# A change to a kernel

A Trainium2 kernel in raw Bass. Each change is traced through the code before it is run; then its result is given, and at the end why.

## The inputs

From the reference program:

~~~python
D_MODEL = 1024
BATCH = 1
SEQ = 512
DEPTH = 2
HEAD_DIM = 64
SB_HEADS = 4
MLA_HEADS = 4
RWKV_HEADS = 8
SB_WIDTH = SB_HEADS * HEAD_DIM
MLA_WIDTH = MLA_HEADS * HEAD_DIM
RWKV_WIDTH = RWKV_HEADS * HEAD_DIM
MIX_WIDTH = SB_WIDTH + MLA_WIDTH + RWKV_WIDTH
MLA_Q_LORA = 192
MLA_KV_LORA = 128
MLA_NOPE_DIM = 64
MLA_ROPE_DIM = 32
MLA_V_DIM = HEAD_DIM
ROPE_THETA = 10000.0
RWKV_DECAY_LORA = 64
RWKV_AAA_LORA = 64
RWKV_GATE_LORA = 128
RWKV_GN_EPS = 64e-5
SB_COLS = 3 * SB_WIDTH
MLA_COLS = MLA_Q_LORA + MLA_KV_LORA + MLA_ROPE_DIM
RWKV_COLS = 3 * RWKV_WIDTH + RWKV_DECAY_LORA + RWKV_AAA_LORA + RWKV_GATE_LORA
IN_COLS = SB_COLS + MLA_COLS + RWKV_COLS
D_FF = 2816
CONV_WIDTH = 3
Q_BLOCK = 128
LN_EPS = 1e-5
RMS_EPS = 1e-6
DEEPNORM_ALPHA = (2 * DEPTH) ** 0.25
DEEPNORM_BETA = (8 * DEPTH) ** -0.25
N_MIXERS = 2
N_LAYERS_A = (DEPTH + N_MIXERS - 1) // N_MIXERS
N_LAYERS_B = DEPTH // N_MIXERS
LRU_WIDTH = D_MODEL
LRU_HEADS = 4
CONV_WIDTH_2 = 4
LRU_C = 8.0
def setup_inputs(seed=0):
    out = dict(first_inputs(seed))
    for name, value in second_inputs(seed + 1).items():
        if name != "x":
            out[name + "_2"] = value
    return out
def setup_inputs(seed=0):
    import zlib
    import numpy as np
    out = dict(_drawn_inputs(seed))
    spreads = {}
    factors = {'mla_q_norm': 8.0,
     'mla_kv_norm': 8.0,
     'rwkv_w2': 8.0,
     'rwkv_a0': 7.211,
     'rwkv_k_k': 5.611,
     'rwkv_k_a': 4.78,
     'rwkv_gn_g': 8.0,
     'rwkv_gn_b': 8.0,
     'ffn_conv_b': 8.0,
     'norm_mix_g_2': 3.414,
     'lru_b_y_2': 8.0,
     'lru_b_in_2': 5.911,
     'lru_conv_b_2': 5.516,
     'lru_b_a_2': 8.0,
     'lru_b_x_2': 8.0,
     'lru_b_out_2': 22.199,
     'norm_ffn_g_2': 3.641,
     'pool_scale_2': 4.137}
    for name, (base, spread) in spreads.items():
        noise = np.random.default_rng([zlib.crc32(name.encode()), seed]).standard_normal(out[name].shape)
        drawn = base * np.exp(spread * noise) if base else spread * noise
        out[name] = __import__('jax').numpy.asarray(drawn.astype(out[name].dtype))
    for name, factor in factors.items():
        out[name] = (out[name] * factor).astype(out[name].dtype)
    return out
~~~

## The kernel

This version passes the check below. Parts that the changes do not touch are left out, as marked.

~~~python
from contextlib import ExitStack, contextmanager
import numpy as np
import concourse.bass as bass
from concourse import mybir
F32 = mybir.dt.float32
F32R = mybir.dt.float32r
I32 = mybir.dt.int32
ALU = mybir.AluOpType
ACT = mybir.ActivationFunctionType
AX_X = mybir.AxisListType.X
P = 128
S = 512
D = 1024
KT = D // P
CHUNK = KT * P
BLOCKS = S // P
DEPTH = 2
HD = 64
F1, F2 = 2816, 4096
GROUPS1 = (8, 8, 6)
GROUPS2 = F2 // P // 8
POOL_WINDOWS = (2, 4, 8, 16)
ALPHA = (2 * DEPTH) ** 0.25
SB_SCALE = HD ** -0.5
MLA_SCALE = (64 + 32) ** -0.5
DECAY = float(np.exp(-0.5))
LN_EPS, RMS_EPS, GN_EPS = 1e-5, 1e-6, 64e-5
NEG = -1e30
LEVELS = (1, 2, 4, 8, 16, 32)
C_WAG, C_KRV = 0, 2
C_SB, C_MLA = 14, 20
C_UP, C_LORA = 23, 25
C_WO = 26
C_FFN = []
# ... lines 35 to 38 left out
LC = _s
SPECIAL1 = (C_UP, C_UP + 1, C_LORA)
C_Y, C_IN, C_AX, C_OUT, C_F0 = 0, 8, 16, 20, 28
C_POOL = C_F0 + 16 * GROUPS2
# ... lines 43 to 45 left out
CHUNKS = DEPTH * LC + LC2
def uses_before(s, special):
    return sum(1 for c in range(s % 2, s, 2) if c not in special)
USES1 = [uses_before(LC + p, SPECIAL1) for p in range(2)]
class Place:
    def __init__(self, pair0, use0, special):
        self.pair0, self.use0, self.special = pair0, use0, special
    def chunk(self, s, i=0):
        return self.pair0 * 2 + s + i * 2
    def landed(self, s, i=0):
        return (self.pair0 + s // 2 + i + 1) * 16
    def use(self, s, i=0):
        return self.use0[s % 2] + uses_before(s, self.special) + i
def place1(layer):
    return Place(layer * (LC // 2), [layer * USES1[0], layer * USES1[1]], SPECIAL1)
PLACE2 = Place(DEPTH * LC // 2, [DEPTH * USES1[0], DEPTH * USES1[1]], SPECIAL2)
LAYER_VECS = [("mu", 14), ("w0", 4), ("a0", 4), ("k_k", 4), ("k_a", 4), ("r_k", 4), ("gn_g", 4),
# ... lines 63 to 68 left out
def columns(vecs):
    at, out = 0, {}
    for name, n in vecs:
        out[name] = at
        at += n
    return out, at
V1, NV1 = columns(LAYER_VECS)
V2, NV2 = columns(VECS2)
CONSTS = [("ident", 128), ("neg_sb", 128), ("neg_mla", 128), ("upper", 128), ("lower", 128),
          ("upper_incl", 128), ("heads", 128), ("ones", 128), ("lev_x", 6 * 128),
          ("lev_xt", 6 * 128), ("rope", S), ("chunk_mask", S), ("pool_fix", 64)]
VC, NVC = columns(CONSTS)
# ... lines 81 to 84 left out
    def put(name, a, n=0):
        c[:, VC[name] + n:VC[name] + n + a.shape[1]] = a
# ... lines 87 to 95 left out
        low = (i // (2 * b) == j // (2 * b)) & (i // b % 2 == 1) & (j // b % 2 == 0)
# ... lines 97 to 106 left out
    for g, win in enumerate(POOL_WINDOWS):
# ... lines 108 to 110 left out
PER = {"layer": 130, "pool": 99}
class Chain:
    def __init__(self, eng, sem, apart=None):
        self.eng, self.sem, self.base, self.n, self.apart = eng, sem, 0, 0, apart
    def __call__(self, ins):
        ins.then_inc(self.sem, 1)
        self.n += 1
        wait = self.apart or type(self.eng).wait_ge
        wait(self.eng, self.sem, self.base + self.n)
    @contextmanager
    def loop(self, count, calls):
        base, n = self.base, self.n
        with self.eng.Fori(0, count) as i:
            self.base, self.n = base + n + i * calls, 0
            yield i
            assert self.n == calls, f"{self.n} calls in the loop's body, {calls} given"
        self.base, self.n = base, n + count * calls
def build(nc, x_in, stream, mod_stream, vecs1, vecs2, consts, out):
    ctx = ExitStack()
    with ctx:
        top = [nc.sbuf_usable_end - nc.sbuf_bytes_remaining + 63]
        top[0] -= top[0] % 64
        limit = nc.sbuf_usable_end
        def at(name, shape, offset, dt=F32):
            size = 4 * int(np.prod(shape[1:]))
            assert offset + size <= limit, (name, offset, size, limit)
            return nc.alloc_sbuf_tensor_at(name, shape, dt, offset=offset)
        def sb(name, shape, dt=F32):
            t = at(name, shape, top[0], dt)
            top[0] += (4 * int(np.prod(shape[1:])) + 31) // 32 * 32
            return t
        x = sb("x", [P, KT, S])
        xh = sb("xh", [P, KT, S], F32R)
        xl = sb("xl", [P, KT, S], F32R)
# ... lines 145 to 156 left out
        krv_at = top[0]
# ... lines 158 to 161 left out
        nt = at("nt", [P, 2, S], krv_at + 12288)
# ... lines 163 to 168 left out
            def __init__(self, start):
                self.at = start
            def __call__(self, name, shape, dt=F32):
                t = at(name, shape, self.at, dt)
                self.at += (4 * int(np.prod(shape[1:])) + 31) // 32 * 32
                return t
        rg = Region(r0)
# ... lines 176 to 189 left out
        rg = Region(at0)
# ... lines 191 to 195 left out
        rg = Region(r0)
# ... lines 197 to 206 left out
        rg = Region(dead0)
# ... lines 208 to 214 left out
        rg = Region(state_at)
# ... lines 216 to 221 left out
        rg = Region(state_at)
        yc = rg("yc", [P, 2, S])
        ysq = rg("ysq", [P, 2, S])
        rg = Region(r0)
        hidh = rg("hidh", [P, 8, S], F32R)
        hidl = rg("hidl", [P, 8, S], F32R)
        hf = rg("hf", [P, 2, S])
        ua = rg("ua", [P, S + 4])
        cv = rg("cv", [P, S])
        gel = rg("gel", [P, S])
        mraw = rg("mraw", [P, 2, KT, P])
        mred = rg("mred", [P, 2, P])
        blk2_at = rg.at
        gate = rg("gate", [P, 8, S])
        rg2 = Region(krv_at + 16384)
        gx = rg2("gx", [P, 2, S])
        ga = rg2("ga", [P, 2, S])
        xc = rg("xc", [P, 8, S])
        rg = Region(blk2_at)
        hp = rg("hp", [P, S + 16])
        cs = rg("cs", [P, S + 16])
        dbank = [ctx.enter_context(nc.psum_tensor(f"dense{i}", [P, S], F32)) for i in range(2)]
        aux = [ctx.enter_context(nc.psum_tensor(f"aux{i}", [P, S], F32)) for i in range(6)]
        def sem(name):
            return ctx.enter_context(nc.semaphore(name))
        def const(name, rows=slice(0, P), n=None, off=0):
            n = n if n is not None else dict(CONSTS)[name]
            return cst[rows, VC[name] + off:VC[name] + off + n]
        def vec(name, t, rows=slice(0, P)):
            return pv[rows, bass.ds(V1[name] + t, 1)]
        def vec2(name, t):
            return pv2[:, bass.ds(V2[name] + t, 1)]
# ... lines 254 to 265 left out
        xh_ready, xl_ready = sem("xh_ready"), sem("xl_ready")
# ... lines 267 to 270 left out
        n_mul, n_aff = sem("n_mul"), sem("n_aff")
# ... lines 272 to 296 left out
            sem("gm_pe"), sem("yc_ready"), sem("ysq_ready"), sem("gv_pe"), sem("gvar_ready"),
            sem("gsd_ready"))
        gn_mul, gn_aff, yf_ready = sem("gn_mul"), sem("gn_aff"), sem("yf_ready")
        ua_zero, ua_ready, conv_done, gel_ready = (sem("ua_zero"), sem("ua_ready"),
                                                   sem("conv_done"), sem("gel_ready"))
        hf_ready, hidh_ready, hidl_ready = sem("hf_ready"), sem("hidh_ready"), sem("hidl_ready")
        lam_a, lam_d, fold_ready = sem("lam_a"), sem("lam_d"), sem("fold_ready")
        xc_ready, ax_pe, ax_read, a_ready = (sem("xc_ready"), sem("ax_pe"), sem("ax_read"),
                                             sem("a_ready"))
        th_ready, m2_ready, m_ready, h_ready = (sem("th_ready"), sem("m2_ready"), sem("m_ready"),
                                                sem("h_ready"))
        y_add, relu_ready, pooled_ready, x_start = (sem("y_add"), sem("relu_ready"),
                                                    sem("pooled_ready"), sem("x_start"))
        out_tile, out_done = sem("out_tile"), sem("out_done")
        UNITS = [(kind, pair, i, e) for kind in ("sb", "mla") for pair in range(2)
                 for i in range(BLOCKS) for e in range(2)]
        NU = len(UNITS)
        MODS = 24
        HATS = {"A": kk, "B": aa, "K": krv[:, 0:4], "R": krv[:, 4:8], "V": krv[:, 8:12]}
        def heads4(a):
            return a.unsqueeze(1).to_broadcast([P, 4, P])
        def mask(name, n=0):
            return heads4(const(name, n=P, off=n * P))
        def bank4(b):
            return b[:].rearrange("q (h t) -> q h t", h=4)
        def wait_apart(eng, sem, value):
            eng.wait_ge(sem, value)
            eng.nop(nofuse=True)
# ... lines 325 to 333 left out
            def load(n, slot):
                sp.wait_ge(lo_done, n - 1)
                sp.dma_start(raw[:, slot, :], stream[n]).then_inc(w_landed[slot], 16)
            def load_mod(m, slot):
                sp.wait_ge(mod_red, m + 1)
                sp.dma_start(mraw[:, slot], mod_stream[m]).then_inc(mod_landed[slot], 16)
# ... lines 340 to 363 left out
        def _(pe):
            def split_product(o, w, w_rows, k_rhs, first, last):
                (slot, cols), (h, l) = w, k_rhs
                a = wh[w_rows, slot].rearrange("p k m -> p (k m)")[:, cols:cols + P]
                b = wl[w_rows, slot].rearrange("p k m -> p (k m)")[:, cols:cols + P]
                pe.matmul(o, a, h, start=first, stop=False)
                pe.matmul(o, a, l, start=False, stop=False)
                return pe.matmul(o, b, h, start=False, stop=last)
            def dense(pl, s, i, h, l, tiles=KT, tile_sem=None, tile_at=0):
                slot = s % 2
                pe.wait_ge(lo_done, pl.chunk(s, i) + 1)
                pe.wait_ge(bank_free[slot], pl.use(s, i))
                for k in range(tiles):
                    if tile_sem is not None:
                        pe.wait_ge(tile_sem, tile_at + k + 1)
                    m = split_product(dbank[slot][:], (slot, k * P), slice(0, P),
                                      (h[:, k, :], l[:, k, :]), k == 0, k == tiles - 1)
                m.then_inc(pe_chunk, 1)
            def section(pl, s, count, h, l, tiles=KT, tile_sem=None, tile_at=0, extra=None,
                        late=None):
                for j in range(2):
# ... lines 385 to 409 left out
            def latent(L, pl):
# ... lines 411 to 431 left out
                for p in range(2):
                    split_product(aux[4 + p][:], (s0, 512 + p * P), slice(0, P),
                                  (xh[:, 6, :], xl[:, 6, :]), True, True).then_inc(up_pe, 1)
                ukv_h = wh[:, s0].rearrange("p k m -> p (k m)")[:, 768:1024]
                ukv_l = wl[:, s0].rearrange("p k m -> p (k m)")[:, 768:1024]
# ... lines 437 to 463 left out
                def turn(u):
                    i = UNITS[u][2]
                    pe.wait_ge(w_ready, L * NU + u + 1)
                    if u >= 2:
                        pe.wait_ge(wT_ready, L * NU + u - 1)
                    for j in range(i + 1):
                        m = pe.transpose(aux[2 + u % 2][:, j * P:(j + 1) * P],
                                         wts[:, u % 2, j * P:(j + 1) * P], const("ident"))
                    m.then_inc(t_ready, 1)
# ... lines 473 to 647 left out
                def mod_sum(m0):
                    def one(i, j):
                        m = m0 + i * 2 + j
                        pe.wait_ge(mod_red, L * 2 * MODS + m + 3)
                        pe.matmul(aux[0][:, bass.ds(m, 1)], mred[:, j, :], const("ones", n=1),
                                  start=True, stop=True).then_inc(mod_pe, 1)
                    return one
# ... lines 655 to 682 left out
            def ffn2(c0, xl_at, hid_at):
                section(pl, c0, 8, xh, xl, tile_sem=xl_ready, tile_at=xl_at)
                section(pl, c0 + 8, 8, hidh, hidl, tile_sem=hidl_ready, tile_at=hid_at)
                with pe.Fori(1, GROUPS2) as g:
                    pg = Place(pl.pair0 + g * 8, [pl.use0[0] + g * 8, pl.use0[1] + g * 8],
                               pl.special)
                    with pe.Fori(0, 4) as i:
                        for j in range(2):
                            dense(pg, c0 + j, i, xh, xl)
                    for j in range(2):
                        dense(pg, c0 + 8 + j, 0, hidh, hidl, 8,
                              hidl_ready if j == 0 else None, hid_at + g * 8)
                    with pe.Fori(1, 4) as i:
                        for j in range(2):
                            dense(pg, c0 + 8 + j, i, hidh, hidl)
# ... lines 698 to 714 left out
        def _(act):
            chain = Chain(act, act_chain)
            def prepare(pl, s, i=0, lead=False):
                slot = s % 2
                act.wait_ge(w_landed[slot], pl.landed(s, i))
                if not lead:
                    act.wait_ge(pe_chunk, pl.chunk(s, i) - 1)
                act.activation(wh[:, slot].rearrange("p k m -> p (k m)"), raw[:, slot, :],
                               ACT.Copy).then_inc(hi_done, 1)
            def done(pl, s, i=0, more=True):
                if more:
                    prepare(pl, s + 2, i)
                else:
                    act.wait_ge(pe_chunk, pl.chunk(s, i) + 1)
            def squares(pl, k, s, m, i=0, j=0):
                act.wait_ge(bank_free[s % 2], pl.use(s, i) + 1)
                act.wait_ge(sums_tile, 8 * k + m + 1)
                act.activation(sq[:, j, :], x[:, m, :], ACT.Square).then_inc(sq_ready, 1)
            def norm_stats(k):
                act.wait_ge(var_ready, k + 1)
                act.activation(stat[:, 2, 0:4], stat[:, 2, 0:4], ACT.Sqrt).then_inc(sd_ready, 1)
            def split_hi(dst, src):
                act.activation(dst, src, ACT.Copy).then_inc(xh_ready, 1)
            def layer_norm(k, g, b, xk):
                norm_stats(k)
                for m in range(KT):
                    act.wait_ge(n_mul, 8 * k + m + 1)
                    act.activation(x[:, m, :], nt[:, m % 2, :], ACT.Identity,
                                   scale=vec(g, m), bias=vec(b, m)).then_inc(n_aff, 1)
                    act.wait_ge(n_aff, 8 * k + m + 1)
                    split_hi(xh[:, m, :], x[:, m, :])
# ... lines 746 to 758 left out
                def keep_own(s, i, dst, col):
                    done(pl, s, i)
                    act.activation(dst, dbank[s % 2][:], ACT.Copy,
                                   scale=one_minus[:, bass.ds(col, 1)]).then_inc(shift_a, 1)
# ... lines 763 to 822 left out
                def turned(u):
                    n = (UNITS[u][2] + 1) * P
                    act.wait_ge(t_ready, L * NU + u + 1)
                    if u >= 2:
                        act.wait_ge(av_done, L * NU + u - 1)
                    act.activation(wT[:, u % 2, 0:n], aux[2 + u % 2][:, 0:n], ACT.Copy)\
                       .then_inc(wT_ready, 1)
                def pair_out(q):
                    act.wait_ge(av_done, L * NU + 8 * q + 8)
                    act.activation(xh[:, q, :], aux[4 + q % 2][:], ACT.Copy)\
                       .then_inc(mixh_ready, 1)
# ... lines 834 to 873 left out
            def stage_block(b, names):
                for name in names:
                    a = act.activation(stage[:, "ABKRV".index(name)],
                                       HATS[name][:, :, bass.ts(b, P)], ACT.Copy)
                a.then_inc(stage_ready, 1)
# ... lines 879 to 906 left out
            def group_norm(L):
                for q in range(2):
# ... lines 909 to 918 left out
                    act.wait_ge(gsd_ready, L * 6 + 3 * q + 2)
                    act.activation(ysq[:], ysq[:], ACT.Exp, scale=-0.5).then_inc(gsd_ready, 1)
                    for r in range(2):
                        p = 2 * q + r
# ... lines 923 to 931 left out
            def hidden_hi(ready, value, slot_i, j):
                act.wait_ge(ready, value)
                act.activation(hidh[:, slot_i, :], hf[:, j, :], ACT.Copy).then_inc(hidh_ready, 1)
            with act.Fori(0, DEPTH) as L:
                pl = place1(L)
# ... lines 937 to 973 left out
            H0 = DEPTH * 22
            act.wait_ge(n_aff, 32)
            def squares_now(k):
                for m in range(KT):
                    act.wait_ge(sums_tile, 8 * k + m + 1)
                    act.activation(sq[:, m % 2, :], x[:, m, :], ACT.Square).then_inc(sq_ready, 1)
            def modulated(k, scale, bias, hi=True):
                act.wait_ge(fold_ready, 1)
                norm_stats(k)
                for m in range(KT):
                    act.wait_ge(n_mul, 8 * k + m + 1)
                    act.activation(nt[:, m % 2, :], nt[:, m % 2, :], ACT.Identity,
                                   scale=scale(m), bias=bias(m)).then_inc(n_aff, 1)
                    if hi:
                        act.wait_ge(n_aff, 8 * k + m + 1)
                        split_hi(xh[:, m, :], nt[:, m % 2, :])
            squares_now(4)
# ... lines 991 to 997 left out
            with act.Fori(0, 4) as i:
                for j in range(2):
                    m = i * 2 + j
                    done(pl, C_IN + j, i)
                    act.wait_ge(xc_ready, m)
                    act.wait_ge(ua_zero, DEPTH + 1)
                    act.activation(ua[:, 3:S + 3], dbank[j][:], ACT.Identity,
                                   bias=vec2("b_in", m)).then_inc(bank_free[j], 1)
                    act.wait_ge(xc_ready, m + 1)
                    act.activation(hidh[:, m, :], xc[:, m, :], ACT.Copy).then_inc(hidh_ready, 1)
            for h in range(4):
                done(pl, C_AX + h)
                if h:
                    act.wait_ge(h_ready, 2 * h)
                for t in range(2):
                    act.activation(ga[:, t, :], aux[t][:], ACT.Sigmoid,
                                   bias=vec2("b_a", 2 * h + t)).then_inc(ax_read, 1)
                for t in range(2):
                    act.activation(gx[:, t, :], aux[2 + t][:], ACT.Sigmoid,
                                   bias=vec2("b_x", 2 * h + t)).then_inc(ax_read, 1)
                act.wait_ge(ax_read, 4 * h + 4)
                for t in range(2):
                    act.activation((gel if t == 0 else cv)[:], ga[:, t, :], ACT.Tanh,
                                   scale=small[:, 7, 2 * h + t:2 * h + t + 1])\
                       .then_inc(th_ready, 1)
                for t in range(2):
                    act.activation(ga[:, t, :], ga[:, t, :], ACT.Exp,
                                   scale=small[:, 6, 2 * h + t:2 * h + t + 1])\
                       .then_inc(a_ready, 1)
                for t in range(2):
                    act.wait_ge(m2_ready, 2 * h + t + 1)
                    b = (gel if t == 0 else cv)[:]
                    act.activation(b, b, ACT.Sqrt, scale=2.0).then_inc(m_ready, 1)
                for t in range(2):
                    act.wait_ge(h_ready, 2 * h + t + 1)
                    split_hi(xh[:, 2 * h + t, :], xc[:, 2 * h + t, :])
            def gated_add(s, i, m, j, scale, bias, k):
                done(pl, s, i)
                act.activation(nt[:, j, :], dbank[j][:], ACT.Identity, scale=scale(m),
                               bias=bias(m)).then_inc(bank_free[j], 1)
            with act.Fori(0, 4) as i:
                for j in range(2):
                    m = i * 2 + j
                    gated_add(C_OUT + j, i, m, j, lambda m: mod[:, 0, bass.ds(16 + m, 1)],
                              lambda m: small[:, 8, bass.ds(m, 1)], 5)
                    act.wait_ge(y_add, m + 1)
                    act.wait_ge(sums_tile, 8 * 5 + m + 1)
                    act.activation(sq[:, j, :], x[:, m, :], ACT.Square).then_inc(sq_ready, 1)
            def ffn2(c0, k, lay, hid0, last):
                modulated(k, lambda m: small[:, 5 if lay == 0 else 10, m:m + 1],
                          lambda m: mod[:, lay, 24 + m:25 + m])
                def group(pg, h0, stats, end):
                    with act.Fori(0, 4) as i:
                        for j in range(2):
                            done(pg, c0 + j, i)
                            t = h0 + i * 2 + j
                            act.wait_ge(hf_ready, t)
                            act.activation(gel[:], dbank[j][:], ACT.Relu)\
                               .then_inc(bank_free[j], 1)
                            hidden_hi(hf_ready, t + 1, i * 2 + j, j)
                    def down(i, more):
                        for j in range(2):
                            done(pg, c0 + 8 + j, i, more)
                            if stats:
                                squares(pg, k + 1, c0 + 8 + j, i * 2 + j, i, j)
                    with act.Fori(0, 3) as i:
                        down(i, True)
                    down(3, not end)
                with act.Fori(0, GROUPS2 - 1) as g:
                    group(Place(pl.pair0 + g * 8, [pl.use0[0] + g * 8, pl.use0[1] + g * 8],
                                pl.special), hid0 + g * 8, False, False)
                g = GROUPS2 - 1
                group(Place(pl.pair0 + g * 8, [u + g * 8 for u in pl.use0], pl.special),
                      hid0 + g * 8, True, last)
            ffn2(C_F0, 5, 0, 0, False)
            norm_stats(6)
            for m in range(KT):
                act.wait_ge(n_mul, 8 * 6 + m + 1)
                act.activation(nt[:, m % 2, :], nt[:, m % 2, :], ACT.Identity,
                               scale=small[:, 9, m:m + 1], bias=mod[:, 1, m:m + 1])\
                   .then_inc(n_aff, 1)
                act.wait_ge(pooled_ready, m + 1)
                split_hi(xh[:, m, :], hp[:, 0:S])
            for c in range(2):
                done(pl, C_POOL + c)
                for o in range(4):
                    m = 4 * c + o
                    if m >= 2:
                        act.wait_ge(y_add, 8 + m - 1)
                    act.activation(nt[:, o % 2, :], aux[o][:], ACT.Copy,
                                   scale=small[:, 11, m:m + 1]).then_inc(ax_read, 1)
                    act.wait_ge(y_add, 8 + m + 1)
                    act.wait_ge(sums_tile, 8 * 7 + m + 1)
                    act.activation(sq[:, o % 2, :], x[:, m, :], ACT.Square).then_inc(sq_ready, 1)
            ffn2(C_F1, 7, 1, 32, True)
            norm_stats(8)
            for m in range(KT):
                act.wait_ge(n_mul, 8 * 8 + m + 1)
                act.activation(x[:, m, :], nt[:, m % 2, :], ACT.Copy,
                               scale=vec2("final_g", m)).then_inc(out_tile, 1)
        @block.vector
        def _(dve):
            chain = Chain(dve, dve_chain)
            tt, stt, ts = dve.tensor_tensor, dve.scalar_tensor_tensor, dve.tensor_scalar
            MUL, ADD, SUB = ALU.mult, ALU.add, ALU.subtract
            def prepare(n, slot):
                dve.wait_ge(hi_done, n + 1)
                tt(wl[:, slot].rearrange("p k m -> p (k m)"), raw[:, slot, :],
                   wh[:, slot].rearrange("p k m -> p (k m)").bitcast(F32), SUB)\
                    .then_inc(lo_done, 1)
            def done(pl, s, i=0, more=True):
                n = pl.chunk(s, i)
                if more:
                    prepare(n + 2, s % 2)
                dve.wait_ge(pe_chunk, n + 1)
            def low(dst, src, hi, ready):
                tt(dst, src, hi.bitcast(F32), SUB).then_inc(ready, 1)
            def norm_scale(k, centred, eps):
                dve.wait_ge(sums_pe, k + 1)
                mean, ex2, var, inv = stat[:, 0, 0:4], stat[:, 0, 4:8], stat[:, 1, 0:4], \
                    stat[:, 2, 0:4]
                if centred:
                    chain(ts(stat[:, 0, :], aux[4][:, 0:8], 1.0 / D, None, MUL))
                    chain(stt(var, mean, -1.0, mean, MUL, MUL))
                    chain(tt(var, var, ex2, ADD))
                    ts(inv, var, 0.0, eps, ALU.max, ADD).then_inc(var_ready, 1)
                else:
                    ts(inv, aux[4][:, 4:8], 1.0 / D, eps, MUL, ADD).then_inc(var_ready, 1)
                dve.wait_ge(sd_ready, k + 1)
                if centred:
                    chain(dve.reciprocal(inv, inv))
                    stt(stat[:, 3, 0:4], mean, -1.0, inv, MUL, MUL).then_inc(stat_ready, 1)
                else:
                    dve.reciprocal(inv, inv).then_inc(stat_ready, 1)
                dve.wait_ge(rows_pe, k + 1)
            def normal(m, centred):
                if centred:
                    chain(tt(nt[:, m % 2, :], x[:, m, :], aux[4][:], MUL))
                    tt(nt[:, m % 2, :], nt[:, m % 2, :], aux[5][:], ADD).then_inc(n_mul, 1)
                else:
                    tt(nt[:, m % 2, :], x[:, m, :], aux[4][:], MUL).then_inc(n_mul, 1)
            def norm_tiles(centred, xh_at, source):
                normal(0, centred)
                for m in range(KT):
                    if m + 1 < KT:
                        if m and not centred:
                            dve.wait_ge(xl_ready, xh_at + m)
                        normal(m + 1, centred)
                    dve.wait_ge(xh_ready, xh_at + m + 1)
                    low(xl[:, m, :], source(m), xh[:, m, :], xl_ready)
            dve.wait_ge(in_landed, 48)
            for m in range(KT):
                dve.wait_ge(xh_ready, m + 1)
                low(xl[:, m, :], x[:, m, :], xh[:, m, :], xl_ready)
            for n in range(2):
# ... lines 1153 to 1163 left out
                def add_previous(s, i, dst, col, k):
                    prepare(pl.chunk(s, i) + 2, s % 2)
                    dve.wait_ge(shift_a, L * 14 + k + 1)
                    stt(dst[:, 1:S] if not callable(dst) else dst(), dbank[s % 2][:, 0:S - 1],
                        vec("mu", col), dst[:, 1:S] if not callable(dst) else dst(), MUL, ADD)\
                        .then_inc(bank_free[s % 2], 1)
# ... lines 1170 to 1177 left out
            def rope(dst, swapped, plain, c):
                tt(rope_t[64:96, 0, :], swapped, const("rope", slice(96, 128)), MUL)
                c(tt(rope_t[64:96, 1, :], plain, const("rope", slice(64, 96)), MUL))
                return tt(dst, rope_t[64:96, 0, :], rope_t[64:96, 1, :], ADD)
            def latent(L, pl):
# ... lines 1183 to 1187 left out
                ts(crs[:, 0, :], aux[0][:], 1.0 / 192, RMS_EPS, MUL, ADD)
                ts(crs[:, 1, :], aux[1][:], 1.0 / 128, RMS_EPS, MUL, ADD).then_inc(c_var, 1)
                dve.wait_ge(c_sd, L * 2 + 2)
                stt(cq[:, 0, :], cq[:, 0, :], vec("q_norm", 0), crs[:, 0, :], MUL, MUL)\
# ... lines 1192 to 1210 left out
                def row_max(u):
                    kind, pair, i, e = UNITS[u]
                    if kind == "sb":
                        return
                    b = u % 2
                    dve.wait_ge(z_ready, L * NU + u + 1)
                    dve.wait_ge(w_act, L * NU + u - 1)
                    chain(dve.reduce_max(small[:, 12, b:b + 1], aux[b][:, 0:(i + 1) * P], AX_X))
                    ts(small[:, 2, b:b + 1], small[:, 12, b:b + 1], -MLA_SCALE, None, MUL)\
                        .then_inc(mx_ready, 1)
# ... lines 1221 to 1236 left out
                def pair_out(q):
                    dve.wait_ge(mixh_ready, L * 8 + q + 1)
                    low(xl[:, q, :], aux[4 + q % 2][:], xh[:, q, :], mixl_ready)
# ... lines 1240 to 1353 left out
            def residual(pl, s, i, m, alpha):
                if alpha:
                    stt(x[:, m, :], x[:, m, :], ALPHA, dbank[s % 2][:], MUL, ADD)\
                        .then_inc(bank_free[s % 2], 1)
                else:
                    tt(x[:, m, :], x[:, m, :], dbank[s % 2][:], ADD)\
                        .then_inc(bank_free[s % 2], 1)
            with chain.loop(DEPTH, PER["layer"]) as L:
# ... lines 1362 to 1376 left out
                for g, tiles in enumerate(GROUPS1):
                    up, down = C_FFN[g]
                    def mod_times_cond(off, i, j):
                        if g == 2:
                            return
                        pairs = L * MODS + (g * MODS + off) // 2 + i
                        dve.wait_ge(mod_landed[j], (pairs + 1) * 16)
                        tt(mraw[:, j], mraw[:, j], cond[:].unsqueeze(2)
                           .to_broadcast([P, KT, P]), MUL).then_inc(mod_mul, 1)
                    with chain.loop(tiles, 2) as i:
                        t = L * 22 + 8 * g + i
# ... lines 1388 to 1398 left out
                        dve.wait_ge(gel_ready, t + 1)
                        tt(hf[:, 0, :], gel[:], dbank[1][:], MUL).then_inc(bank_free[1], 1)
                        dve.wait_ge(hidh_ready, t + 1)
                        low(hidl[:, i, :], hf[:, 0, :], hidh[:, i, :], hidl_ready)
# ... lines 1403 to 1414 left out
            dve.wait_ge(mod_out, DEPTH)
            def fold(dst, l, at, gain):
                return stt(small[:, dst, :], mod[:, l, at:at + 8], 1.0, gain, ADD, MUL)
            def gain(name, l):
                return pv2[:, V2[name] + 8 * l:V2[name] + 8 * l + 8]
# ... lines 1420 to 1431 left out
            with chain.loop(4, 6) as i:
                for j in range(2):
# ... lines 1434 to 1437 left out
                             MUL, ADD))
                    chain(stt(xc[:, m, :], ua[:, 2:S + 2], vec2("conv2", m), xc[:, m, :],
                              MUL, ADD))
                    chain(stt(xc[:, m, :], ua[:, 1:S + 1], vec2("conv1", m), xc[:, m, :],
                              MUL, ADD))
                    stt(xc[:, m, :], ua[:, 0:S], vec2("conv0", m), xc[:, m, :], MUL, ADD)\
                        .then_inc(xc_ready, 1)
                    dve.wait_ge(hidh_ready, H0 + m + 1)
                    low(hidl[:, m, :], xc[:, m, :], hidh[:, m, :], hidl_ready)
            for h in range(4):
                done(pl, C_AX + h)
                dve.wait_ge(ax_read, 4 * h + 4)
                dve.wait_ge(xc_ready, 2 * h + 2)
                buf = (gel[:], cv[:])
                for t in range(2):
                    tt(gx[:, t, :], gx[:, t, :], xc[:, 2 * h + t, :], MUL)
                for t in range(2):
                    dve.wait_ge(th_ready, 2 * h + t + 1)
                    chain(ts(nt[:, t, :], buf[t], 1.0, None, ADD))
                    chain(dve.reciprocal(nt[:, t, :], nt[:, t, :]))
                    tt(buf[t], buf[t], nt[:, t, :], MUL).then_inc(m2_ready, 1)
                for t in range(2):
                    dve.wait_ge(m_ready, 2 * h + t + 1)
                    dve.wait_ge(a_ready, 2 * h + t + 1)
                    m = 2 * h + t
                    chain(tt(gx[:, t, :], gx[:, t, :], buf[t], MUL))
                    chain(dve.tensor_tensor_scan(xc[:, m, :], ga[:, t, :], gx[:, t, :], 0.0,
                                                 MUL, ADD))
                    tt(xc[:, m, :], xc[:, m, :], gate[:, m, :], MUL).then_inc(h_ready, 1)
                for t in range(2):
                    m = 2 * h + t
                    dve.wait_ge(xh_ready, 48 + m + 1)
                    low(xl[:, m, :], xc[:, m, :], xh[:, m, :], xl_ready)
            with dve.Fori(0, 4) as i:
                for j in range(2):
                    m = i * 2 + j
                    done(pl, C_OUT + j, i)
                    dve.wait_ge(bank_free[j], pl.use(C_OUT + j, i) + 1)
                    tt(x[:, m, :], x[:, m, :], nt[:, j, :], ADD).then_inc(y_add, 1)
            def ffn2(c0, k, lay, xh_at, hid0, hidh0, last):
                norm_scale(k, False, RMS_EPS)
                norm_tiles(False, xh_at, lambda m: nt[:, m % 2, :])
                def group(pg, h0, end):
                    with dve.Fori(0, 4) as i:
                        for j in range(2):
                            t = h0 + i * 2 + j
                            done(pg, c0 + j, i)
                            dve.wait_ge(bank_free[j], pg.use(c0 + j, i) + 1)
                            tt(hf[:, j, :], gel[:], gel[:], MUL).then_inc(hf_ready, 1)
                            dve.wait_ge(hidh_ready, t + hidh0 + 1)
                            low(hidl[:, i * 2 + j, :], hf[:, j, :], hidh[:, i * 2 + j, :],
                                hidl_ready)
                    def down(i, more):
                        for j in range(2):
                            m = i * 2 + j
                            done(pg, c0 + 8 + j, i, more)
                            stt(x[:, m, :], dbank[j][:], mod[:, lay, bass.ds(40 + m, 1)],
                                x[:, m, :], MUL, ADD).then_inc(bank_free[j], 1)
                    with dve.Fori(0, 3) as i:
                        down(i, True)
                    down(3, not end)
                with dve.Fori(0, GROUPS2 - 1) as g:
                    group(Place(pl.pair0 + g * 8, [pl.use0[0] + g * 8, pl.use0[1] + g * 8],
                                pl.special), hid0 + g * 8, False)
                g = GROUPS2 - 1
                group(Place(pl.pair0 + g * 8, [u + g * 8 for u in pl.use0], pl.special),
                      hid0 + g * 8, last)
            ffn2(C_F0, 5, 0, 56, 0, H0 + 8, False)
            norm_scale(6, False, RMS_EPS)
            chain(dve.memset(cs[:, 0:16], 0.0))
            normal(0, False)
            for m in range(KT):
                win = POOL_WINDOWS[m // 2]
                if m + 1 < KT:
                    normal(m + 1, False)
                dve.wait_ge(n_aff, 8 * 6 + m + 1)
                h = nt[:, m % 2, :]
                chain(dve.tensor_tensor_scan(cs[:, 16:S + 16],
                                             const("ones", n=1).to_broadcast([P, S]), h, 0.0,
                                             MUL, ADD))
                chain(tt(hp[:, 0:S], cs[:, 16:S + 16], cs[:, 16 - win:S + 16 - win], SUB))
                chain(tt(hp[:, 0:16], hp[:, 0:16],
                         const("pool_fix", n=16, off=16 * (m // 2)), MUL))
                stt(hp[:, 0:S], hp[:, 0:S], 1.0 / win, h, MUL, SUB).then_inc(pooled_ready, 1)
                dve.wait_ge(xh_ready, 64 + m + 1)
                low(xl[:, m, :], hp[:, 0:S], xh[:, m, :], xl_ready)
            for c in range(2):
                done(pl, C_POOL + c)
                for o in range(4):
                    m = 4 * c + o
                    dve.wait_ge(ax_read, 16 + m + 1)
                    tt(x[:, m, :], x[:, m, :], nt[:, o % 2, :], ADD).then_inc(y_add, 1)
            ffn2(C_F1, 7, 1, 72, 32, H0 + 8, True)
            norm_scale(8, False, RMS_EPS)
            for m in range(KT):
# ... lines 1533 to 1536 left out
        def _(pool):
# ... lines 1538 to 1541 left out
            def clear_sums(k, ready, value, centred=False):
                pool.wait_ge(sums_pe, k)
                wait_apart(pool, ready, value)
                if centred:
                    pool.memset(norm_sum[:], 0.0)
                chain(pool.memset(norm_sq[:], 0.0))
            def sum_tiles(k, centred=False):
                with pool.Fori(0, 4) as i:
                    for j in range(2):
                        m = i * 2 + j
                        pool.wait_ge(sq_ready, 8 * k + m + 1)
                        pool.wait_ge(sums_tile, 8 * k + m + 2)
                        if centred:
                            pool.tensor_tensor(norm_sum[:], norm_sum[:], x[:, m, :], ALU.add)
                        pool.tensor_tensor(norm_sq[:], norm_sq[:], sq[:, j, :], ALU.add)\
                            .then_inc(sums_tile, 1)
            with chain.loop(DEPTH, PER["pool"]) as L:
                pool.wait_ge(vecs_landed, 16 * (L + 1))
                wait_apart(pool, n_aff, L * 16)
                chain(pool.tensor_copy(pv[:], pv_next[:]))
                pool.tensor_scalar(one_minus[:, 0:14], pv[:, V1["mu"]:V1["mu"] + 14], -1.0, 1.0,
                                   ALU.mult, ALU.add)
                pool.tensor_scalar(one_minus[:, 14:18], pv[:, V1["k_a"]:V1["k_a"] + 4], -1.0, 1.0,
                                   ALU.mult, ALU.add).then_inc(vecs_ready, 1)
                wait_apart(pool, krot_ready, L + 1)
                for h in range(4):
# ... lines 1568 to 1571 left out
                with pool.Fori(0, BLOCKS) as b:
                    B = L * 4 + b
# ... lines 1574 to 1593 left out
                        pool.wait_ge(mod_mul, m + 1)
                        w = mraw[:, j]
                        chain(pool.tensor_tensor(w[:, 0:4], w[:, 0:4], w[:, 4:8], ALU.add))
                        chain(pool.tensor_tensor(w[:, 0:2], w[:, 0:2], w[:, 2:4], ALU.add))
                        pool.wait_ge(mod_pe, m)
                        pool.tensor_tensor(mred[:, j, :], w[:, 0], w[:, 1], ALU.add)\
                            .then_inc(mod_red, 1)
                clear_sums(L * 2 + 1, n_aff, L * 16 + 8, True)
                sum_tiles(L * 2 + 1, True)
            for k, ready, value in ((4, n_aff, 32), (5, xc_ready, 8), (6, n_aff, 48),
                                    (7, n_aff, 56), (8, n_aff, 64)):
                clear_sums(k, ready, value)
                if k == 4:
                    pool.memset(ua[:, 0:3], 0.0).then_inc(ua_zero, 1)
                sum_tiles(k)
def rows(a, k0, n=P):
    r = np.zeros((n, a.shape[1]), np.float32)
    part = a[k0:k0 + n]
    r[:part.shape[0]] = part
    return r
def chunk_of(w, cols, k0=0, tiles=KT):
    c = np.zeros((P, KT, P), np.float32)
    for k in range(tiles):
        c[:, k, :] = w[k0 + k * P:k0 + (k + 1) * P, cols]
    return c.reshape(P, CHUNK)
# ... lines 1619 to 1666 left out
    def square(w):
        return w.reshape(2, P, 2, P).transpose(1, 2, 0, 3).reshape(P, 512)
# ... lines 1669 to 1680 left out
def feature_columns(vecs, total, values):
    out = np.zeros((P, total), np.float32)
    at = 0
    for name, n in vecs:
        v = np.zeros(n * P, np.float32)
        flat = np.ravel(values[name])
        v[:flat.size] = flat
        out[:, at:at + n] = v.reshape(n, P).T
        at += n
    return out
def kernel(**inputs):
# ... lines 1692 to 1723 left out
    args = [nc.dram_tensor(n, v.shape, F32, kind="ExternalInput").ap() for n, v in arrays.items()]
    out = nc.dram_tensor("y_t", (KT, P, S), F32, kind="ExternalOutput").ap()
# ... lines 1726 to 1730 left out
~~~

## The check

Each version is built for the chip and then run in the instruction-level simulator with its race detector on. The run must end, and the outputs must be finite and agree with the reference within bounds. A version can fail by a data race, a semaphore race, a deadlock, NaN or inf, wrong values, a read of memory that it has not written, or a refusal by the build. The simulator fills memory that was never written with NaN and refuses most reads of bytes that still belong to an earlier tile.

## Change 1, to the kernel above

~~~diff
--- before.py
+++ after.py
@@ -229,17 +229,18 @@
         ua = rg("ua", [P, S + 4])
         cv = rg("cv", [P, S])
         gel = rg("gel", [P, S])
+        mraw_at = rg.at
         mraw = rg("mraw", [P, 2, KT, P])
         mred = rg("mred", [P, 2, P])
         blk2_at = rg.at
         gate = rg("gate", [P, 8, S])
-        rg2 = Region(krv_at + 16384)
-        gx = rg2("gx", [P, 2, S])
-        ga = rg2("ga", [P, 2, S])
+        ga = at("ga", [P, 4, S], krv_at + 16384)
+        gx = at("gx", [P, 4, S], mraw_at)
         xc = rg("xc", [P, 8, S])
         rg = Region(blk2_at)
-        hp = rg("hp", [P, S + 16])
-        cs = rg("cs", [P, S + 16])
+        hp = rg("hp", [P, 2, S])
+        cs = rg("cs", [P, 2, S + 16])
+        tb = [hf[:, 0, :], hf[:, 1, :], gel[:], cv[:]]
         dbank = [ctx.enter_context(nc.psum_tensor(f"dense{i}", [P, S], F32)) for i in range(2)]
         aux = [ctx.enter_context(nc.psum_tensor(f"aux{i}", [P, S], F32)) for i in range(6)]
         def sem(name):
@@ -303,8 +304,10 @@
         lam_a, lam_d, fold_ready = sem("lam_a"), sem("lam_d"), sem("fold_ready")
         xc_ready, ax_pe, ax_read, a_ready = (sem("xc_ready"), sem("ax_pe"), sem("ax_read"),
                                              sem("a_ready"))
-        th_ready, m2_ready, m_ready, h_ready = (sem("th_ready"), sem("m2_ready"), sem("m_ready"),
-                                                sem("h_ready"))
+        th_ready, a2_ready, m2_ready, m_ready, h_ready = (
+            sem("th_ready"), sem("a2_ready"), sem("m2_ready"), sem("m_ready"), sem("h_ready"))
+        window_ready, gx_ready = sem("window_ready"), sem("gx_ready")
+        cs_ready = sem("cs_ready")
         y_add, relu_ready, pooled_ready, x_start = (sem("y_add"), sem("relu_ready"),
                                                     sem("pooled_ready"), sem("x_start"))
         out_tile, out_done = sem("out_tile"), sem("out_done")
@@ -1005,32 +1008,44 @@
                                    bias=vec2("b_in", m)).then_inc(bank_free[j], 1)
                     act.wait_ge(xc_ready, m + 1)
                     act.activation(hidh[:, m, :], xc[:, m, :], ACT.Copy).then_inc(hidh_ready, 1)
-            for h in range(4):
+            def gates(h):
                 done(pl, C_AX + h)
-                if h:
-                    act.wait_ge(h_ready, 2 * h)
+                o = 2 * (h % 2)
+                if h >= 2:
+                    act.wait_ge(h_ready, 2 * h - 2)
                 for t in range(2):
-                    act.activation(ga[:, t, :], aux[t][:], ACT.Sigmoid,
+                    act.activation(ga[:, o + t, :], aux[t][:], ACT.Sigmoid,
                                    bias=vec2("b_a", 2 * h + t)).then_inc(ax_read, 1)
                 for t in range(2):
-                    act.activation(gx[:, t, :], aux[2 + t][:], ACT.Sigmoid,
+                    act.activation(gx[:, o + t, :], aux[2 + t][:], ACT.Sigmoid,
                                    bias=vec2("b_x", 2 * h + t)).then_inc(ax_read, 1)
                 act.wait_ge(ax_read, 4 * h + 4)
                 for t in range(2):
-                    act.activation((gel if t == 0 else cv)[:], ga[:, t, :], ACT.Tanh,
+                    act.activation(tb[o + t], ga[:, o + t, :], ACT.Tanh,
                                    scale=small[:, 7, 2 * h + t:2 * h + t + 1])\
                        .then_inc(th_ready, 1)
                 for t in range(2):
-                    act.activation(ga[:, t, :], ga[:, t, :], ACT.Exp,
+                    act.activation(ga[:, o + t, :], ga[:, o + t, :], ACT.Exp,
                                    scale=small[:, 6, 2 * h + t:2 * h + t + 1])\
                        .then_inc(a_ready, 1)
                 for t in range(2):
+                    act.wait_ge(a_ready, 2 * h + t + 1)
+                    act.wait_ge(m2_ready, 2 * h)
+                    act.activation(nt[:, t, :], ga[:, o + t, :], ACT.Square)\
+                       .then_inc(a2_ready, 1)
+            def roots(h):
+                o = 2 * (h % 2)
+                for t in range(2):
                     act.wait_ge(m2_ready, 2 * h + t + 1)
-                    b = (gel if t == 0 else cv)[:]
-                    act.activation(b, b, ACT.Sqrt, scale=2.0).then_inc(m_ready, 1)
+                    act.activation(tb[o + t], tb[o + t], ACT.Sqrt).then_inc(m_ready, 1)
                 for t in range(2):
                     act.wait_ge(h_ready, 2 * h + t + 1)
                     split_hi(xh[:, 2 * h + t, :], xc[:, 2 * h + t, :])
+            gates(0)
+            for h in range(1, 4):
+                gates(h)
+                roots(h - 1)
+            roots(3)
             def gated_add(s, i, m, j, scale, bias, k):
                 done(pl, s, i)
                 act.activation(nt[:, j, :], dbank[j][:], ACT.Identity, scale=scale(m),
@@ -1077,7 +1092,7 @@
                                scale=small[:, 9, m:m + 1], bias=mod[:, 1, m:m + 1])\
                    .then_inc(n_aff, 1)
                 act.wait_ge(pooled_ready, m + 1)
-                split_hi(xh[:, m, :], hp[:, 0:S])
+                split_hi(xh[:, m, :], hp[:, m % 2, :])
             for c in range(2):
                 done(pl, C_POOL + c)
                 for o in range(4):
@@ -1444,30 +1459,31 @@
                         .then_inc(xc_ready, 1)
                     dve.wait_ge(hidh_ready, H0 + m + 1)
                     low(hidl[:, m, :], xc[:, m, :], hidh[:, m, :], hidl_ready)
-            for h in range(4):
+            def one_minus_a2(h):
                 done(pl, C_AX + h)
-                dve.wait_ge(ax_read, 4 * h + 4)
-                dve.wait_ge(xc_ready, 2 * h + 2)
-                buf = (gel[:], cv[:])
-                for t in range(2):
-                    tt(gx[:, t, :], gx[:, t, :], xc[:, 2 * h + t, :], MUL)
                 for t in range(2):
                     dve.wait_ge(th_ready, 2 * h + t + 1)
-                    chain(ts(nt[:, t, :], buf[t], 1.0, None, ADD))
-                    chain(dve.reciprocal(nt[:, t, :], nt[:, t, :]))
-                    tt(buf[t], buf[t], nt[:, t, :], MUL).then_inc(m2_ready, 1)
+                    dve.wait_ge(a2_ready, 2 * h + t + 1)
+                    b = tb[2 * (h % 2) + t]
+                    stt(b, nt[:, t, :], 1.0, b, ADD, MUL).then_inc(m2_ready, 1)
+            def scan(h):
                 for t in range(2):
-                    dve.wait_ge(m_ready, 2 * h + t + 1)
-                    dve.wait_ge(a_ready, 2 * h + t + 1)
-                    m = 2 * h + t
-                    chain(tt(gx[:, t, :], gx[:, t, :], buf[t], MUL))
-                    chain(dve.tensor_tensor_scan(xc[:, m, :], ga[:, t, :], gx[:, t, :], 0.0,
+                    m, o = 2 * h + t, 2 * (h % 2) + t
+                    dve.wait_ge(m_ready, m + 1)
+                    dve.wait_ge(gx_ready, m + 1)
+                    chain(tt(gx[:, o, :], gx[:, o, :], tb[o], MUL))
+                    chain(dve.tensor_tensor_scan(xc[:, m, :], ga[:, o, :], gx[:, o, :], 0.0,
                                                  MUL, ADD))
                     tt(xc[:, m, :], xc[:, m, :], gate[:, m, :], MUL).then_inc(h_ready, 1)
                 for t in range(2):
                     m = 2 * h + t
                     dve.wait_ge(xh_ready, 48 + m + 1)
                     low(xl[:, m, :], xc[:, m, :], xh[:, m, :], xl_ready)
+            one_minus_a2(0)
+            for h in range(1, 4):
+                one_minus_a2(h)
+                scan(h - 1)
+            scan(3)
             with dve.Fori(0, 4) as i:
                 for j in range(2):
                     m = i * 2 + j
@@ -1504,23 +1520,28 @@
                       hid0 + g * 8, last)
             ffn2(C_F0, 5, 0, 56, 0, H0 + 8, False)
             norm_scale(6, False, RMS_EPS)
-            chain(dve.memset(cs[:, 0:16], 0.0))
+            chain(dve.memset(cs[:, :, 0:16], 0.0))
             normal(0, False)
+            def pooled(m):
+                dve.wait_ge(window_ready, m + 1)
+                stt(hp[:, m % 2, :], hp[:, m % 2, :], 1.0 / POOL_WINDOWS[m // 2],
+                    nt[:, m % 2, :], MUL, SUB).then_inc(pooled_ready, 1)
+                dve.wait_ge(xh_ready, 64 + m + 1)
+                low(xl[:, m, :], hp[:, m % 2, :], xh[:, m, :], xl_ready)
             for m in range(KT):
-                win = POOL_WINDOWS[m // 2]
+                dve.wait_ge(n_aff, 8 * 6 + m + 1)
+                if m >= 2:
+                    dve.wait_ge(window_ready, m - 1)
+                dve.tensor_tensor_scan(cs[:, m % 2, 16:S + 16],
+                                       const("ones", n=1).to_broadcast([P, S]),
+                                       nt[:, m % 2, :], 0.0, MUL, ADD).then_inc(cs_ready, 1)
+                if m:
+                    pooled(m - 1)
                 if m + 1 < KT:
+                    if m:
+                        dve.wait_ge(pooled_ready, m)
                     normal(m + 1, False)
-                dve.wait_ge(n_aff, 8 * 6 + m + 1)
-                h = nt[:, m % 2, :]
-                chain(dve.tensor_tensor_scan(cs[:, 16:S + 16],
-                                             const("ones", n=1).to_broadcast([P, S]), h, 0.0,
-                                             MUL, ADD))
-                chain(tt(hp[:, 0:S], cs[:, 16:S + 16], cs[:, 16 - win:S + 16 - win], SUB))
-                chain(tt(hp[:, 0:16], hp[:, 0:16],
-                         const("pool_fix", n=16, off=16 * (m // 2)), MUL))
-                stt(hp[:, 0:S], hp[:, 0:S], 1.0 / win, h, MUL, SUB).then_inc(pooled_ready, 1)
-                dve.wait_ge(xh_ready, 64 + m + 1)
-                low(xl[:, m, :], hp[:, 0:S], xh[:, m, :], xl_ready)
+            pooled(KT - 1)
             for c in range(2):
                 done(pl, C_POOL + c)
                 for o in range(4):
@@ -1600,8 +1621,31 @@
                             .then_inc(mod_red, 1)
                 clear_sums(L * 2 + 1, n_aff, L * 16 + 8, True)
                 sum_tiles(L * 2 + 1, True)
+            def window(m):
+                h, win, c = hp[:, m % 2, :], POOL_WINDOWS[m // 2], cs[:, m % 2, :]
+                pool.wait_ge(cs_ready, m + 1)
+                if m >= 2:
+                    pool.wait_ge(xl_ready, 64 + m - 1)
+                chain(pool.tensor_tensor(h, c[:, 16:S + 16], c[:, 16 - win:S + 16 - win],
+                                         ALU.subtract))
+                pool.tensor_tensor(h[:, 0:16], h[:, 0:16],
+                                   const("pool_fix", n=16, off=16 * (m // 2)), ALU.mult)\
+                    .then_inc(window_ready, 1)
+            def gated_inputs():
+                for h in range(4):
+                    pool.wait_ge(ax_read, 4 * h + 4)
+                    for t in range(2):
+                        o = 2 * (h % 2) + t
+                        pool.tensor_tensor(gx[:, o, :], gx[:, o, :], xc[:, 2 * h + t, :],
+                                           ALU.mult).then_inc(gx_ready, 1)
             for k, ready, value in ((4, n_aff, 32), (5, xc_ready, 8), (6, n_aff, 48),
                                     (7, n_aff, 56), (8, n_aff, 64)):
+                if k == 5:
+                    pool.wait_ge(xc_ready, 8)
+                    gated_inputs()
+                if k == 7:
+                    for m in range(KT):
+                        window(m)
                 clear_sums(k, ready, value)
                 if k == 4:
                     pool.memset(ua[:, 0:3], 0.0).then_inc(ua_zero, 1)
~~~

### Trace

1. Hunks in order.
   - Buffers: `ga` becomes [P,4,S] at `krv_at + 16384`, `gx` becomes [P,4,S] at `mraw_at`, `hp` [P,2,S], `cs` [P,2,S+16]. `tb` lists hf0, hf1, gel, cv.
   - Semaphores: `a2_ready`, `window_ready`, `gx_ready` and `cs_ready` are added.
   - ACT gates: split into `gates(h)` and `roots(h)`, pipelined by one head. A Square goes into `nt`, and the Sqrt loses its scale 2.0.
   - ACT pooling: only the source of `split_hi` changes, to `hp[:, m % 2, :]`.
   - DVE gates: `one_minus_a2(h)` and `scan(h)`, also pipelined.
   - DVE pooling: scan into `cs[m%2]`, then `pooled(m - 1)`, then `normal(m + 1)`.
   - Pool: `window(m)` before `clear_sums(7)`, and `gated_inputs()` before `clear_sums(5)`.

2. Space. Old gx and ga took 4096 bytes each from `krv_at + 16384`. New `ga` takes 4*512*4 = 8192 bytes, the same range, and `nt` ends at 12288 + 4096 = 16384 below it. `mraw` is 2*8*128*4 = 8192 bytes, exactly the size of new `gx`, so `mred` is untouched. `hp` (4096) plus `cs` (4224) lie inside the 16384 bytes of `gate`, whose last read is in `scan(3)`. The cursor `rg` for `xc` does not move. Layout closes.

3. Is `mraw` still in use when ACT first writes `gx`? Pool's last addition from `mraw` raises `mod_red`, PE waits for that before its modulation sum, and DVE waits `mod_out` at DEPTH before the folds. ACT waits `fold_ready` in `modulated`. The increments of `mod_out` and `fold_ready` and DVE's wait on `mod_pe` are in lines left out, but the printed waits form the rest of the chain.

4. Arithmetic. With a = exp(-y) and t = tanh(y), the old form is 2t/(1+t) = 1 - a². The new one is `stt(b, nt, 1.0, b, ADD, MUL)` = (a² + 1)·t = 1 - a², and the Sqrt has no scale. Values agree.

5. Gates, order by hand. ACT runs g0, g1, r0, g2, r1, g3, r2, r3, and DVE runs o0, o1, s0, o2, s1, o3, s2, s3.
   - g0: ga0/1, gx0/1, tb0/1. Square into nt waits `a_ready` 1, 2 and `m2_ready` 0.
   - g1: slots 2, 3. Its Square waits `m2_ready` 2, given by o0.
   - r0: `m2_ready` 1, 2, then `m_ready` 1, 2. s0 waits those and `gx_ready` 1, 2.
   - g2 reuses slots 0, 1 after `h_ready` 2, given by s0. g3 waits `h_ready` 4, given by s1.
   
   Every giver comes earlier in its own stream than anything that depends on it, so this part moves.

6. Can slot reuse race? DVE reads tb and ga in the chained ops that precede `h_ready`. Pool's read of `gx` precedes `gx_ready`, which DVE waits before that. ACT's wait on `h_ready` covers all three. The Tanh read of `ga` precedes the in-place Exp on ACT with no wait between them, the same pair as in the old code, which passes the check. The Square has an explicit `a_ready` wait. Closed.

7. Pool's `gated_inputs`: `xc_ready` 8 orders the conv writes, and `ax_read` 4h + 4 the sigmoids. DVE overwrites `xc[m]` only after `gx_ready` m + 1, and Pool raises these in m order. Operands are fp32 in SBUF, so the no-PSUM rule for GpSimd holds. `sum_tiles(5)` is needed only from C_OUT, after all four heads. Closed.

8. `nt` between phases: before g0 the last readers are the `low` calls of norm 4, passed on by `xl_ready` and PE's chunks. Before C_OUT the last reader is o3, and r3 waits `m2_ready` 8. Closed.

9. Leftover use of `hf`: the printed layer code reads hf0 before `hidl_ready`. The section between (ACT 991-997, DVE 1420-1431) is left out and is not judged.

10. Pooling, Pool side: `window(m)` waits `cs_ready` m + 1 and, for m >= 2, `xl_ready` 64 + m - 1, which is the `low` of tile m - 2. The base is right, since `low` for tile m raises it to 64 + m + 1. `window(0)` needs only DVE's first scan. Closed.

11. Pooling, DVE side, first trips. `n_aff` stands at 48 before norm 6 (`clear_sums` uses 48 for k = 6 and 56 for k = 7).
    - Before the loop: `normal(0, False)` raises `n_mul` to 49.
    - m = 0: `dve.wait_ge(n_aff, 8 * 6 + m + 1)` is 49. The scan raises `cs_ready` to 1. `if m:` skips `pooled`. `normal(1)` raises `n_mul` to 50.
    - m = 1: waits `n_aff` 50. Only after that come the scan and `pooled(0)`, which raises `pooled_ready` to 1.

12. Who raises `n_aff` to 50? The ACT loop, whose body the diff leaves in the same order. At m = 0 it waits `n_mul` 49, does the affine, raises `n_aff` to 49, then meets `act.wait_ge(pooled_ready, m + 1)`, value 1. The affine of m = 1, the only source of `n_aff` 50, stands after that wait in ACT's stream.

13. Could `pooled_ready` reach 1 some other way? Its only printed increment is in `pooled(m)`, and the first call, `pooled(0)`, stands in DVE's trip m = 1 behind the `n_aff` 50 wait. In the old code DVE waited `n_aff` 49, pooled tile 0 and raised `pooled_ready` in trip 0, so ACT could continue. The new DVE order runs one tile behind, while ACT's loop was not moved ahead to match. ACT waits for `pooled_ready` 1 and DVE waits for `n_aff` 50: a cycle of two.

14. Could Pool break it? `window(0)` completes and raises `window_ready` to 1, but DVE has not reached that wait. `window(1)` waits `cs_ready` 2, behind the same DVE wait. PE waits for the tiles of C_POOL. Nothing else feeds the cycle.

15. The slot waits of later trips would be consistent (`normal(2)` waits `pooled_ready` 1, and `cs` reuse at m = 2 waits `window_ready` 1), but they are never reached.

16. Weighing: the layout, the arithmetic and the gate pipeline close on the printed lines, with a small remainder in hidden ones. The pooling cycle does not depend on timing and holds on every schedule. Forecast: the run gets through the first feed-forward of block 2 and stops in the pooling norm, ACT at `pooled_ready` 1 and DVE at `n_aff` 50.

Verdict before the run: it deadlocks (chance of passing: 2 in 100).

### Result

The version deadlocked.

~~~text
DeadlockException: Deadlock detected!
simulate(): machine quiescent with 57 timeline(s) still parked — deadlock:
  core 0 I-10312: parked on SemWait { wait: SyncWait { sync_type: semaphore, id: 224, ant_name: Some("cs_ready"), wait_mode: sem_ge_imm, wait_value: Some(2), wait_reg: None }, receive_overhead_ns: 35 }
  core 0 I-10436: parked on SemWait { wait: SyncWait { sync_type: semaphore, id: 106, ant_name: Some("lo_done"), wait_mode: sem_ge_reg, wait_value: None, wait_reg: Some("SP_tmp_274") }, receive_overhead_ns: 0 }
  core 0 I-3973: parked on SemWait { wait: SyncWait { sync_type: semaphore, id: 120, ant_name: Some("xl_ready"), wait_mode: sem_ge_imm, wait_value: Some(68), wait_reg: None }, receive_overhead_ns: 29 }
~~~

## Trying a fix

Steps 11 to 13 found this cycle. `cs_ready` 2 is Pool's `window(1)`; `xl_ready` 68 is likely PE's pooling wait, and both sit behind it. The message is cut at three of 57. ACT must issue affine m before waiting to split tile m - 1, matching DVE's lag.

~~~diff
--- before.py
+++ after.py
@@ -1092,6 +1092,9 @@
                                scale=small[:, 9, m:m + 1], bias=mod[:, 1, m:m + 1])\
                    .then_inc(n_aff, 1)
-                act.wait_ge(pooled_ready, m + 1)
-                split_hi(xh[:, m, :], hp[:, m % 2, :])
+                if m:
+                    act.wait_ge(pooled_ready, m)
+                    split_hi(xh[:, m - 1, :], hp[:, (m - 1) % 2, :])
+            act.wait_ge(pooled_ready, KT)
+            split_hi(xh[:, KT - 1, :], hp[:, (KT - 1) % 2, :])
             for c in range(2):
                 done(pl, C_POOL + c)
~~~

ACT now raises `n_aff` 50 before waiting for `pooled_ready` 1. Its split of tile m - 1 supplies `xh_ready` 64 + m, and DVE then reaches `normal(m + 1)`. The two slots of `nt` and `hp` are protected by `pooled_ready` and `xl_ready`, and all totals stay the same. The remaining risk is a race or a wrong value that the deadlock hid, in the pooling or in the left-out consumers; the printed waits make that unlikely. Chance of passing: 86 in 100.

The patched version passed the check.

The run confirms that the cycle is gone and that the simulator reported no race or wrong value that it had hidden; the patched version was not run on a chip. The patch cures the fault. It gives up no part of the change and adds no semaphore or count: the split of tile m - 1 now stands behind affine m, as DVE's lag needs. Reading `xl_ready` 68 as PE's wait rests on left-out lines.

## Why change 1 failed

The rule comes from the code: each engine runs its own stream in order, so two waits are never met when the only raiser of each stands behind the other in the partner's stream. Before the change, DVE's trip 0 itself held the `pooled_ready` increment for tile 0, so ACT could split in the same trip.

A chip would hang as well: the code's semaphore waits are unsatisfiable, a cause that the Trainium skill's page on debugging hangs lists.

The trace in hindsight. Steps 11 to 13 decided it, and step 14 foretold Pool's printed wait, since DVE makes only one scan. The base of 48 for `n_aff` recounts: two layers give 32, and norms 4 and 5 add 8 each.

Step 3 rested partly on left-out lines for `mod_out` and `fold_ready`, and step 9 left `hf` open. The patched version keeps both layouts, so the check found no fault there. Its pass also bears out what steps 4 to 8 conclude, though not the strict FIFO reason in step 6, under the simulator only. Step 15's later trips ran as well, with ACT's splits moved to one tile behind its affines. The trace named no second fault.

To carry over. When one engine's loop is delayed by a tile, so that it needs the partner's tile m + 1 before it gives the result of tile m, write out both streams for the first two trips and check that the partner issues tile m + 1 before it waits for that result.
